# Rotary embedding of the second layer's q/k projection tiles: multiply and half swap split between VectorE and ScalarE, with a new release of the tile's bank

A Trainium2 kernel in raw Bass, reviewed for correctness before it was run.

## The reference

~~~python
import math
import jax, jax.numpy as jnp
from jax import lax
import numpy as np
D_MODEL = 1024
BATCH = 1
SEQ = 512
DEPTH = 2
N_MIXERS = 2
N_DIFF_LAYERS = (DEPTH + 1) // 2
N_SWA_LAYERS = DEPTH // 2
DIFF_HEADS = 8
DIFF_HEAD_DIM = D_MODEL // DIFF_HEADS // 2
DIFF_Q_BLOCK = 128
SWA_Q_HEADS = 16
SWA_KV_HEADS = 4
SWA_GROUP = SWA_Q_HEADS // SWA_KV_HEADS
SWA_HEAD_DIM = D_MODEL // SWA_Q_HEADS
WINDOW = 128
SWA_BLOCK = WINDOW
ROPE_DIM = 64
ROPE_THETA = 10000.0
D_FF = 2816
CONV_WIDTH = 3
PLE_DIM = 256
EPS = 1e-6
def rms_norm(x, g):
    xf = x.astype(jnp.float32)
    y = xf * lax.rsqrt(jnp.mean(xf * xf, axis=-1, keepdims=True) + EPS)
    return (y * g.astype(jnp.float32)).astype(x.dtype)
def rope_tables(positions):
    inv_freq = ROPE_THETA ** (-jnp.arange(0, ROPE_DIM, 2, dtype=jnp.float32) / ROPE_DIM)
    ang = positions.astype(jnp.float32)[..., None] * inv_freq
    return jnp.cos(ang), jnp.sin(ang)
def apply_rope(x, cos, sin):
    xf = x.astype(jnp.float32)
    x1, x2 = jnp.split(xf, 2, axis=-1)
    c, s = cos[:, :, None, :], sin[:, :, None, :]
    return jnp.concatenate([x1 * c - x2 * s, x2 * c + x1 * s], axis=-1).astype(x.dtype)
def diff_attention(h, w_qkv, w_o, lam, subln, cos, sin, layer_idx):
    B, S, _ = h.shape
    H, d = DIFF_HEADS, DIFF_HEAD_DIM
    q, k, v = jnp.split(h @ w_qkv, 3, axis=-1)
    q = apply_rope(q.reshape(B, S, 2 * H, d), cos, sin)
    k = apply_rope(k.reshape(B, S, 2 * H, d), cos, sin)
    v = v.reshape(B, S, H, 2 * d)
    lam_init = 0.8 - 0.6 * math.exp(-0.3 * layer_idx)
    lf = lam.astype(jnp.float32)
    lam_full = jnp.exp(jnp.sum(lf[0] * lf[1])) - jnp.exp(jnp.sum(lf[2] * lf[3])) + lam_init
    scale = d ** -0.5
    nb = S // DIFF_Q_BLOCK
    q_blocks = jnp.moveaxis(q.reshape(B, nb, DIFF_Q_BLOCK, 2 * H, d), 1, 0)
    def one_block(qb):
        s = jnp.einsum('bqhd,bkhd->bhqk', qb, k).astype(jnp.float32) * scale
        pr = jax.nn.softmax(s, axis=-1).reshape(B, H, 2, DIFF_Q_BLOCK, S)
        a = (pr[:, :, 0] - lam_full * pr[:, :, 1]).astype(v.dtype)
        return jnp.einsum('bhqk,bkhe->bqhe', a, v)
    o = lax.map(one_block, q_blocks)
    o = jnp.moveaxis(o, 0, 1).reshape(B, S, H, 2 * d)
    o = rms_norm(o, subln) * (1.0 - lam_init)
    return o.reshape(B, S, H * 2 * d) @ w_o
def windowed_gqa(h, w_qkv, w_o, sinks, cos, sin):
    B, S, _ = h.shape
    Hq, Hkv, G, d, L = SWA_Q_HEADS, SWA_KV_HEADS, SWA_GROUP, SWA_HEAD_DIM, SWA_BLOCK
    nb = S // L
    q, k, v = jnp.split(h @ w_qkv, [Hq * d, Hq * d + Hkv * d], axis=-1)
    q = apply_rope(q.reshape(B, S, Hq, d), cos, sin).reshape(B, nb, L, Hkv, G, d)
    k = apply_rope(k.reshape(B, S, Hkv, d), cos, sin)
    v = v.reshape(B, S, Hkv, d)
    def band(t):
        tp = jnp.pad(t, ((0, 0), (L, L), (0, 0), (0, 0))).reshape(B, nb + 2, L, Hkv, d)
        return jnp.concatenate([tp[:, :-2], tp[:, 1:-1], tp[:, 2:]], axis=2)
    kb, vb = band(k), band(v)
    s = jnp.einsum('bnqhgd,bnchd->bnhgqc', q, kb).astype(jnp.float32) * (d ** -0.5)
    blk = jnp.arange(nb)[:, None, None] * L
    qpos = blk + jnp.arange(L)[None, :, None]
    kpos = blk - L + jnp.arange(3 * L)[None, None, :]
    mask = (jnp.abs(kpos - qpos) <= WINDOW) & (kpos >= 0) & (kpos < S)
    s = jnp.where(mask[None, :, None, None], s, -jnp.inf)
    sink = sinks.astype(jnp.float32).reshape(1, 1, Hkv, G, 1, 1)
    m = jnp.maximum(jnp.max(s, axis=-1, keepdims=True), sink)
    e = jnp.exp(s - m)
    pr = e / (jnp.sum(e, axis=-1, keepdims=True) + jnp.exp(sink - m))
    o = jnp.einsum('bnhgqc,bnchd->bnqhgd', pr.astype(v.dtype), vb).reshape(B, S, Hq * d)
    return o @ w_o
def conv_ffn(h, w_up, conv_w, conv_b, w_down):
    S = h.shape[1]
    u = h @ w_up
    pad = CONV_WIDTH // 2
    up = jnp.pad(u, ((0, 0), (pad, pad), (0, 0)))
    u = sum(up[:, t:t + S] * conv_w[t] for t in range(CONV_WIDTH)) + conv_b
    gate, val = jnp.split(u, 2, axis=-1)
    return (jax.nn.silu(gate) * val) @ w_down
def first_inputs(seed: int = 0) -> dict:
    key = jax.random.key(seed)
    ks = jax.random.split(key, 24)
    D = D_MODEL
    def nrm(k, shape, scale):
        return jax.random.normal(k, shape, jnp.float32) * scale
    return {
        "x": nrm(ks[0], (BATCH, SEQ, D), 1.0),
        "p": nrm(ks[1], (DEPTH, BATCH, SEQ, PLE_DIM), 1.0),
        "positions": jnp.broadcast_to(jnp.arange(SEQ, dtype=jnp.int32), (BATCH, SEQ)),
        "attn_norm": 1.0 + nrm(ks[2], (DEPTH, D), 0.05),
        "ffn_norm": 1.0 + nrm(ks[3], (DEPTH, D), 0.05),
        "ple_norm": 1.0 + nrm(ks[4], (DEPTH, D), 0.05),
        "final_norm": 1.0 + nrm(ks[5], (D,), 0.05),
        "diff_w_qkv": nrm(ks[6], (N_DIFF_LAYERS, D, 3 * D), D ** -0.5),
        "diff_w_o": nrm(ks[7], (N_DIFF_LAYERS, D, D), D ** -0.5),
        "diff_lambda": nrm(ks[8], (N_DIFF_LAYERS, 4, DIFF_HEAD_DIM), 0.1),
        "diff_subln": 1.0 + nrm(ks[9], (N_DIFF_LAYERS, 2 * DIFF_HEAD_DIM), 0.05),
        "swa_w_qkv": nrm(ks[10], (N_SWA_LAYERS, D, (SWA_Q_HEADS + 2 * SWA_KV_HEADS) * SWA_HEAD_DIM), D ** -0.5),
        "swa_w_o": nrm(ks[11], (N_SWA_LAYERS, SWA_Q_HEADS * SWA_HEAD_DIM, D), D ** -0.5),
        "swa_sinks": nrm(ks[12], (N_SWA_LAYERS, SWA_Q_HEADS), 0.5),
        "ffn_w_up": nrm(ks[13], (DEPTH, D, 2 * D_FF), D ** -0.5),
        "ffn_conv_w": nrm(ks[14], (DEPTH, CONV_WIDTH, 2 * D_FF), CONV_WIDTH ** -0.5),
        "ffn_conv_b": nrm(ks[15], (DEPTH, 2 * D_FF), 0.02),
        "ffn_w_down": nrm(ks[16], (DEPTH, D_FF, D), D_FF ** -0.5),
        "ple_w_proj": nrm(ks[17], (DEPTH, PLE_DIM, D), PLE_DIM ** -0.5),
        "ple_w_gate": nrm(ks[18], (DEPTH, D, D), D ** -0.5),
    }
def first_block(x, p, positions, attn_norm, ffn_norm, ple_norm, final_norm,
              diff_w_qkv, diff_w_o, diff_lambda, diff_subln,
              swa_w_qkv, swa_w_o, swa_sinks,
              ffn_w_up, ffn_conv_w, ffn_conv_b, ffn_w_down,
              ple_w_proj, ple_w_gate):
    cos, sin = rope_tables(positions)
    h = x
    for i in range(DEPTH):
        j = i // N_MIXERS
        hn = rms_norm(h, attn_norm[i])
        if i % N_MIXERS == 0:
            mix = diff_attention(hn, diff_w_qkv[j], diff_w_o[j], diff_lambda[j], diff_subln[j], cos, sin, i)
        else:
            mix = windowed_gqa(hn, swa_w_qkv[j], swa_w_o[j], swa_sinks[j], cos, sin)
        h = h + mix
        h = h + conv_ffn(rms_norm(h, ffn_norm[i]), ffn_w_up[i], ffn_conv_w[i], ffn_conv_b[i], ffn_w_down[i])
        gate = jax.nn.sigmoid(rms_norm(h, ple_norm[i]) @ ple_w_gate[i])
        h = h + (p[i] @ ple_w_proj[i]) * gate
    return rms_norm(h, final_norm)
DEPTH_2 = 1
CONV_CH = D_MODEL // 2
CONV_WIDTH_2 = 31
N_HEADS = 8
HEAD_DIM = 64
ATTN_WIDTH = N_HEADS * HEAD_DIM
D_FF_2 = ((8 * D_MODEL // 3 + 255) // 256) * 256
Q_BLOCK = 128
COL_SIZES = (2 * CONV_CH,
             ATTN_WIDTH,
             ATTN_WIDTH,
             ATTN_WIDTH,
             N_HEADS,
             D_MODEL,
             D_MODEL)
IN_COLS = sum(COL_SIZES)
COL_SPLITS = tuple(int(s) for s in np.cumsum(COL_SIZES)[:-1])
def rmsnorm(x, g):
    xf = x.astype(jnp.float32)
    inv = lax.rsqrt(jnp.mean(xf * xf, axis=-1, keepdims=True) + EPS)
    return (xf * inv).astype(x.dtype) * g
def layernorm(x, g, b):
    xf = x.astype(jnp.float32)
    mu = jnp.mean(xf, axis=-1, keepdims=True)
    var = jnp.mean(jnp.square(xf - mu), axis=-1, keepdims=True)
    return ((xf - mu) * lax.rsqrt(var + EPS)).astype(x.dtype) * g + b
def causal_depthwise_conv(a, w, b):
    out = lax.conv_general_dilated(
        a, w[:, None, :], window_strides=(1,), padding=[(CONV_WIDTH_2 - 1, 0)],
        dimension_numbers=("NWC", "WIO", "NWC"), feature_group_count=CONV_CH)
    return out + b
def conformer_conv_branch(a_in, w_dw, b_dw, g_ln, b_ln, w_out):
    a = a_in[..., :CONV_CH] * jax.nn.sigmoid(a_in[..., CONV_CH:])
    a = causal_depthwise_conv(a, w_dw, b_dw)
    a = jax.nn.silu(layernorm(a, g_ln, b_ln))
    return a @ w_out
def forgetting_attention(q, k, v, f_logit, b_forget, g_q, g_k):
    B, S, _ = q.shape
    nb = S // Q_BLOCK
    def heads(t, g):
        t = t.reshape(B, S, N_HEADS, HEAD_DIM)
        if g is not None:
            t = rmsnorm(t, g)
        return t.transpose(0, 2, 1, 3)
    qh, kh, vh = heads(q, g_q), heads(k, g_k), heads(v, None)
    log_f = jax.nn.log_sigmoid(f_logit.astype(jnp.float32) + b_forget.astype(jnp.float32))
    c = jnp.cumsum(log_f, axis=1).transpose(0, 2, 1)
    scale = HEAD_DIM ** -0.5
    q_blocks = qh.reshape(B, N_HEADS, nb, Q_BLOCK, HEAD_DIM).transpose(2, 0, 1, 3, 4)
    c_blocks = c.reshape(B, N_HEADS, nb, Q_BLOCK).transpose(2, 0, 1, 3)
    k_pos = jnp.arange(S)
    def one_block(args):
        qi, ci, i = args
        s = jnp.einsum("bhqd,bhkd->bhqk", qi, kh).astype(jnp.float32) * scale
        s = s + ci[..., :, None] - c[:, :, None, :]
        q_pos = i * Q_BLOCK + jnp.arange(Q_BLOCK)
        s = jnp.where(k_pos[None, :] <= q_pos[:, None], s, -jnp.inf)
        p = jax.nn.softmax(s, axis=-1).astype(vh.dtype)
        return jnp.einsum("bhqk,bhkd->bhqd", p, vh)
    out = lax.map(one_block, (q_blocks, c_blocks, jnp.arange(nb)))
    return out.transpose(1, 0, 3, 2, 4).reshape(B, S, ATTN_WIDTH)
def second_inputs(seed: int = 0) -> dict:
    key = jax.random.key(seed)
    ks = jax.random.split(key, 20)
    f32 = jnp.float32
    def nrm(k, shape, fan_in):
        return jax.random.normal(k, shape, f32) * fan_in ** -0.5
    def gain(k, shape):
        return 1.0 + 0.02 * jax.random.normal(k, shape, f32)
    return {
        "x": jax.random.normal(ks[0], (BATCH, SEQ, D_MODEL), f32),
        "g_mix": gain(ks[1], (DEPTH_2, D_MODEL)),
        "w_in": nrm(ks[2], (DEPTH_2, D_MODEL, IN_COLS), D_MODEL),
        "b_forget": jax.random.uniform(ks[3], (DEPTH_2, N_HEADS), f32, 2.0, 5.0),
        "w_dw": nrm(ks[4], (DEPTH_2, CONV_WIDTH_2, CONV_CH), CONV_WIDTH_2),
        "b_dw": 0.02 * jax.random.normal(ks[5], (DEPTH_2, CONV_CH), f32),
        "g_conv_ln": gain(ks[6], (DEPTH_2, CONV_CH)),
        "b_conv_ln": 0.02 * jax.random.normal(ks[7], (DEPTH_2, CONV_CH), f32),
        "w_conv_out": nrm(ks[8], (DEPTH_2, CONV_CH, D_MODEL), CONV_CH),
        "g_q": gain(ks[9], (DEPTH_2, HEAD_DIM)),
        "g_k": gain(ks[10], (DEPTH_2, HEAD_DIM)),
        "w_attn_out": nrm(ks[11], (DEPTH_2, ATTN_WIDTH, D_MODEL), ATTN_WIDTH),
        "w_out": nrm(ks[12], (DEPTH_2, D_MODEL, D_MODEL), D_MODEL),
        "g_ffn": gain(ks[13], (DEPTH_2, D_MODEL)),
        "w_ffn_in": nrm(ks[14], (DEPTH_2, D_MODEL, 2 * D_FF_2), D_MODEL),
        "w_ffn_out": nrm(ks[15], (DEPTH_2, D_FF_2, D_MODEL), D_FF_2),
    }
def second_block(x, g_mix, w_in, b_forget, w_dw, b_dw, g_conv_ln, b_conv_ln, w_conv_out,
              g_q, g_k, w_attn_out, w_out, g_ffn, w_ffn_in, w_ffn_out):
    for l in range(DEPTH_2):
        h = rmsnorm(x, g_mix[l])
        proj = h @ w_in[l]
        a_in, q, k, v, f_logit, gate_a, gate_b = jnp.split(proj, COL_SPLITS, axis=-1)
        y_conv = conformer_conv_branch(a_in, w_dw[l], b_dw[l], g_conv_ln[l],
                                       b_conv_ln[l], w_conv_out[l])
        y_attn = forgetting_attention(q, k, v, f_logit, b_forget[l], g_q[l], g_k[l]) @ w_attn_out[l]
        merged = jax.nn.sigmoid(gate_a) * y_conv + jax.nn.sigmoid(gate_b) * y_attn
        x = x + merged @ w_out[l]
        h2 = rmsnorm(x, g_ffn[l])
        gu = h2 @ w_ffn_in[l]
        x = x + (jax.nn.silu(gu[..., :D_FF_2]) * gu[..., D_FF_2:]) @ w_ffn_out[l]
    return x
def setup_inputs(seed=0):
    out = dict(first_inputs(seed))
    for name, value in second_inputs(seed + 1).items():
        if name != "x":
            out[name + "_2"] = value
    return out
def reference(
    x, p, positions, attn_norm, ffn_norm, ple_norm, final_norm, diff_w_qkv, diff_w_o,
    diff_lambda, diff_subln, swa_w_qkv, swa_w_o, swa_sinks, ffn_w_up, ffn_conv_w, ffn_conv_b,
    ffn_w_down, ple_w_proj, ple_w_gate, g_mix_2, w_in_2, b_forget_2, w_dw_2, b_dw_2,
    g_conv_ln_2, b_conv_ln_2, w_conv_out_2, g_q_2, g_k_2, w_attn_out_2, w_out_2, g_ffn_2,
    w_ffn_in_2, w_ffn_out_2,
):
    x = first_block(
        x, p, positions, attn_norm, ffn_norm, ple_norm, final_norm, diff_w_qkv, diff_w_o,
        diff_lambda, diff_subln, swa_w_qkv, swa_w_o, swa_sinks, ffn_w_up, ffn_conv_w,
        ffn_conv_b, ffn_w_down, ple_w_proj, ple_w_gate,
    )
    return second_block(
        x, g_mix_2, w_in_2, b_forget_2, w_dw_2, b_dw_2, g_conv_ln_2, b_conv_ln_2, w_conv_out_2,
        g_q_2, g_k_2, w_attn_out_2, w_out_2, g_ffn_2, w_ffn_in_2, w_ffn_out_2,
    )
_drawn_inputs = setup_inputs
def setup_inputs(seed=0):
    import zlib
    import numpy as np
    out = dict(_drawn_inputs(seed))
    spreads = {}
    factors = {'ple_norm': 5.292,
     'swa_sinks': 8.0,
     'ffn_conv_b': 3.106,
     'g_mix_2': 5.589,
     'b_dw_2': 4.161,
     'g_conv_ln_2': 22.287,
     'b_conv_ln_2': 23.206,
     'g_q_2': 8.0,
     'g_k_2': 8.0,
     'g_ffn_2': 10.949}
    for name, (base, spread) in spreads.items():
        noise = np.random.default_rng([zlib.crc32(name.encode()), seed]).standard_normal(out[name].shape)
        drawn = base * np.exp(spread * noise) if base else spread * noise
        out[name] = __import__('jax').numpy.asarray(drawn.astype(out[name].dtype))
    for name, factor in factors.items():
        out[name] = (out[name] * factor).astype(out[name].dtype)
    return out
~~~

## The kernel before

This version passed the check below.

Parts that the change does not touch are left out, as marked.

~~~python
from contextlib import ExitStack
import numpy as np
import concourse.bass as bass
from concourse import mybir
ALU = mybir.AluOpType
ACT = mybir.ActivationFunctionType
F32 = mybir.dt.float32
F32R = mybir.dt.float32r
I32 = mybir.dt.int32
AX = mybir.AxisListType.X
P = 128
T = 512
TB = T // P
D = 1024
KC = D // P
FC = 2816 // P
PARTS = (8, 8, 6)
PART0 = (0, 8, 16)
RING = 4
RAWS = 2
BANKS = 7
EPS = 1e-6
TAPS = 31
CONV = 512
CT = CONV // P
PADW = T + TAPS - 1
LAM_INIT = 0.8 - 0.6 * float(np.exp(-0.3 * 0))
QSCALE = 64.0 ** -0.5
NEG = -1e30
STAGES = [("qk1a", 2, 2), ("v1", 8, 8), ("qk1", 14, 14),
# ... lines 31 to 41 left out
STAGE_BANKS = {"qk1a": (4, 5), "v1": (0, 1, 2, 3, 6, 2, 3, 0), "qk1": (1, 0), "o1a": (0, 1),
# ... lines 43 to 54 left out
SLABS = _s
assert SLABS % RING == 0
JOIN = ([("gate", m) for m in range(6)] + [("conv", 0), ("gate", 6), ("gate", 7)]
        + [("conv", q) for q in range(1, 4)])
JOIN_SLAB, JOIN_TILE = {}, {}
# ... lines 60 to 63 left out
PCOLS = {}
# ... lines 65 to 71 left out
NPAR = _c
CCOLS = {}
# ... lines 74 to 78 left out
NCON = _c
# ... lines 80 to 118 left out
def qk3(t):
    return ("qk3a", 0, t) if t < 2 else ("qk3", 0, t - 2)
def tile_of(stage, i, j):
    banks = STAGE_BANKS.get(stage, (0, 1, 2, 3))
    bank = banks[j % len(banks)]
    earlier = sum(banks[t % len(banks)] == bank for t in range(j))
    return bank, BEFORE[stage][bank] + earlier + i
def build(nc, xT, pT, posd, wts, par, con, lamd, outT):
    ctx = ExitStack()
    with ctx:
        def sb(name, shape, dt=F32):
            return ctx.enter_context(nc.sbuf_tensor(name, shape, dt))
        def sem(name):
            return ctx.enter_context(nc.semaphore(name))
# ... lines 133 to 135 left out
        X = sb("X", [P, KC, T])
# ... lines 137 to 142 left out
        R = sb("R", [P, T])
# ... lines 144 to 147 left out
        AR = sb("AR", [P, 9344])
# ... lines 149 to 172 left out
        PS = ctx.enter_context(nc.psum_tensor("PS", [P, 8, T], F32))
# ... lines 174 to 185 left out
        def ccon(name, a=0, b=None):
            o, e = CCOLS[name]
            return con_sb[:, o + a:(e if b is None else o + b)]
        def f32(a):
            return a.bitcast(F32)
# ... lines 191 to 195 left out
        ones = one.broadcast_to((P, P))
        rC, rS = ar(0)[:, 0, :], ar(512)[:, 0, :]
        swap, qraw = ar(1024, 2), ar(2048, 2)
        prob = ar(3072, 4)
        OA = ar(5120, 8)
        us, cv, av = ar(0, 4), ar(2048, 4), ar(4096, 2)
        PT = ar(8192, 2)
        gt, gu, pp = ar(0, 2), ar(1024, 2), ar(4096, 8)
        atmp, prob3, qraw3, OA3 = ar(0, 6), ar(0, 4), ar(2048, 2), ar(3072, 4)
        G, t3, t6 = ar(0, 8), ar(4096, 2), ar(4096, 6)
        apad = AR[:, 5120:5120 + CT * PADW].rearrange("p (c t) -> p c t", c=CT)
        cvo = ar(7296, 4)
        frow = AR[0:8, 3072:3072 + 3 * T].rearrange("p (n t) -> p n t", n=3)
        angs = ar(5120, 6)
        raw_ready = [sem(f"raw_ready{n}") for n in range(RAWS)]
        hi_ready = sem("hi_ready")
        lo_ready = sem("lo_ready")
        slab_done = sem("slab_done")
        tile_free = [sem(f"tile_free{n}") for n in range(BANKS)]
        par_in, con_in, pos_in, lam_in, p_in = (
            sem("par_in"), sem("con_in"), sem("pos_in"), sem("lam_in"), sem("p_in"))
        x_in = [sem(f"x_in{n}") for n in range(4)]
        consts_ready, swapped_ready = sem("consts_ready"), sem("swapped_ready")
        trig_ready = sem("trig_ready")
        sq_ready, sq_used = sem("sq_ready"), sem("sq_used")
        xhi_ready, x_split = sem("xhi_ready"), sem("x_split")
        ss_done, root_ready, r_ready = sem("ss_done"), sem("root_ready"), sem("r_ready")
        rcol_ready, rspread = sem("rcol_ready"), sem("rspread")
        vhi_ready, pad_ready = sem("vhi_ready"), sem("pad_ready")
        sin_ready, exchanged = sem("sin_ready"), [sem(f"exchanged{n}") for n in range(2)]
        swap_ready, rope_ready, qhi_ready, q_ready = (
            sem("swap_ready"), sem("rope_ready"), sem("qhi_ready"), sem("q_ready"))
        score_done, max_ready, exp_ready, prob_ready = (
            sem("score_done"), sem("max_ready"), sem("exp_ready"), sem("prob_ready"))
        trans_done, pthi_ready, pt_ready, pv_done, o_ready = (
            sem("trans_done"), sem("pthi_ready"), sem("pt_ready"), sem("pv_done"), sem("o_ready"))
        osq_ready, osum_done, oroot_ready, orinv_ready = (
            sem("osq_ready"), sem("osum_done"), sem("oroot_ready"), sem("orinv_ready"))
        ovar_ready, half_done = sem("ovar_ready"), sem("half_done")
        obc_done, onorm_ready, ohi_ready, o_split = (
            sem("obc_done"), sem("onorm_ready"), sem("ohi_ready"), sem("o_split"))
        mid_ready, conv_done, silu_ready, act_ready, ahi_ready, act_split = (
            sem("mid_ready"), sem("conv_done"), sem("silu_ready"), sem("act_ready"),
            sem("ahi_ready"), sem("act_split"))
        phi_ready, p_split = sem("phi_ready"), sem("p_split")
        sig_ready = sem("sig_ready")
        sdiff_ready, sink_ready = sem("sdiff_ready"), sem("sink_ready")
        ple_added = sem("ple_added")
        mixc_ready = sem("mixc_ready")
        asig_ready, a_ready, taps_done = sem("asig_ready"), sem("a_ready"), sem("taps_done")
        mean_done, cen_ready, csq_ready, var_done, croot_ready, cn_ready = (
# ... lines 247 to 258 left out
        NORMS = ["attn0", "ffn0", "ple0", "attn1", "ffn1", "ple1", "final", "mix", "ffn2"]
        SPLITS = [n for n in NORMS if n != "mix"]
        GAIN = {"attn0": ("attn_norm", 0), "attn1": ("attn_norm", 8), "ffn0": ("ffn_norm", 0),
                "ffn1": ("ffn_norm", 8), "ple0": ("ple_norm", 0), "ple1": ("ple_norm", 8),
                "final": ("both", 0), "ffn2": ("g_ffn", 0)}
        BUF = {"attn0": 0, "ffn0": 1, "ple0": 1, "attn1": 0, "ffn1": 1, "ple1": 1, "final": 0, "ffn2": 0}
        TAPS_A_TILE = 5
        TAPS_A_STEP = (3, 3, 2, 1)
        ABUF = {0: 0, 1: 0, 2: 1}
        PAIRS = {1: 8, 2: 8, 3: 4}
# ... lines 269 to 284 left out
        GROUP = 2
# ... lines 286 to 294 left out
        PROJ = {1: "qk1", 2: "kq2", 3: "qk3"}
        AHEAD = {1: 1, 2: 2, 3: 1}
        HP = {1: 1, 2: 2, 3: 2}
        BATCHES = ((0, 4), (4, 6), (6, 8))
        OSUMS = {5: 0, 9: 1, 13: 2, 17: 3, 23: 4, 25: 5, 30: 6}
        OVARS = {17: 0, 25: 1}
        OROOTS = {18: 0, 26: 1}
        SPREAD = {19: 0, 20: 1, 21: 2, 22: 3, 27: 4, 28: 5}
        OHIGH = {24: (0, 1), 25: (2, 3), 28: (4,), 29: (5,)}
        OLOW = {25: (0, 1), 26: (2, 3), 29: (4,), 30: (5,)}
        OTILE = {26: 0, 27: 1, 28: 2, 29: 3, 30: 4, 31: 5}
        OSPLIT = {29: (0, 1, 2), 30: (3, 4), 31: (5, 6)}
        BEGUN = {1: {-1: 0}, 2: {-2: 0, -1: 1}, 3: {-2: 2, -1: 3}}
        NPROJ = {1: 14, 2: 8, 3: 8}
# ... lines 309 to 315 left out
        def spread_bank(h):
            return 6 if h < 6 else 4 + h % 2
        def finished(kind, g):
            if g < 0:
                return BEGUN[kind].get(g)
            p = piece(kind, g)
            return p[0] if p and p[1] == p[2] - 1 else None
        def probs(kind):
            return prob3 if kind == 3 else prob
        def place_of(kind, t):
            if kind == 1:
                return t + 2, (t // 2 + 1) % 2, t % 2
# ... lines 328 to 347 left out
        def _(sp):
# ... lines 349 to 354 left out
            def exchange(n):
                sp.wait_ge(sin_ready, n - 1)
                sp.wait_ge(rope_ready, n - 1)
                for to, of in ((0, 32), (32, 0), (64, 96), (96, 64)):
                    sp.dma_start(swap[to:to + 32, n % 2, :], qraw[of:of + 32, n % 2, :])\
# ... lines 360 to 368 left out
            for m in range(KC):
                bank, before = tile_of("down2.2", m // 4, m % 4)
                sp.wait_ge(tile_free[bank], before + 2)
                sp.dma_start(outT[:, m, :], X[:, m, :]).then_inc(out_stored, 16)
            sp.wait_ge(out_stored, 16 * KC)
# ... lines 374 to 383 left out
        def _(pe):
# ... lines 385 to 392 left out
            def open_tile(stage, i, j):
                bank, before = tile_of(stage, i, j)
                pe.wait_ge(tile_free[bank], before + 1)
                return PS[:, bank, :]
            def tile(stage, i, j, hi, lo, nk, ready=None, halfway=None):
# ... lines 398 to 490 left out
            def first_pair(stage, norm, meanwhile=None):
                hi, lo, ready = split_of(norm)
                for k in range(KC):
# ... lines 494 to 496 left out
                    for t in range(2):
# ... lines 498 to 504 left out
                        if k == KC - 1:
                            last.then_inc(slab_done, 1 + (t == 1 and meanwhile is not None))
            def all_values(kind):
                stage = f"v{kind}"
                for t in range(4, 8) if kind == 1 else range(4):
                    bank, before = tile_of(stage, 0, t)
                    pe.wait_ge(tile_free[bank], before + 2)
            def scores(kind, g):
                j, qb = g // 4, g % 4
# ... lines 514 to 520 left out
                if qb == 0:
                    pe.wait_ge(q_ready, QT0[kind] + {1: 2 * j + 2, 2: 2 if j == 0 else j + 3,
                                                     3: 2 * j + 2}[kind])
                    if kind == 3 and j == 0:
                        pe.wait_ge(cc_ready, 1)
                outs = []
                for s in range(2):
# ... lines 528 to 531 left out
                    if kind == 2 and g == 1 and s == 1:
                        bank, before = tile_of("kq2", 0, 0)
                        pe.wait_ge(tile_free[bank], before + 2)
                    rows, cols = slice(64 * s, 64 * s + 64), slice(qb * P, qb * P + P)
                    keys = slice(first * P, (first + nb) * P)
# ... lines 537 to 747 left out
            pe.wait_ge(p_split, 5)
            pe.wait_ge(tile_free[6], 3)
            for k in range(KC):
                last = mm3(PS[0:8, 6, :], wfhi[:, 8 * k:8 * k + 8], wflo[:, 8 * k:8 * k + 8],
# ... lines 752 to 815 left out
        def _(act):
# ... lines 817 to 826 left out
            def freed(stage, i, j):
                bank, before = tile_of(stage, i, j)
                act.wait_ge(tile_free[bank], before + 2)
            def square_and_high(norm, m, slot):
                n = NORMS.index(norm)
                c = KC * n + m
                if norm in GAIN:
                    name, col = GAIN[norm]
                    act.activation(chunks(Bhi[BUF[norm]])[:, m, :], X[:, m, :], ACT.Copy,
                                   scale=gain(name, col, m)).then_inc(xhi_ready, 1)
                if not (n == 0 and m < 2):
                    act.wait_ge(sq_used, c - 1)
                act.activation(sq[:, slot, :], X[:, m, :], ACT.Square).then_inc(sq_ready, 1)
# ... lines 840 to 853 left out
            def residual(stage, norm, last=False):
                if norm:
                    act.wait_ge(r_ready, NORMS.index(norm))
                def body(i):
                    for j in range(4):
                        used(stage, i, j, not (last and i == 1))
                        if norm:
                            freed(stage, i, j)
                            square_and_high(norm, 4 * i + j, j % 2)
                rounds(2, body)
            def values(stage, halves, slabs, width):
                for hf in halves:
# ... lines 866 to 871 left out
                        act.wait_ge(rcol_ready, 1 + NORMS.index({"v1": "attn0", "v2": "attn1", "v3": "mix"}[stage]))
                        if stage != "v1":
                            act.wait_ge(pad_ready, {"v2": 4, "v3": 8}[stage])
                    for t in range(TB):
                        bank, _ = tile_of(stage, 0, hf * TB + t)
                        if stage == "v1":
                            outs = [(Bhi[1][:, :].rearrange("p (k n) -> p k n", k=TB)
                                     [:, t, hf * T:hf * T + T], PS[:, bank, :])]
                        else:
                            outs = padded(stage, Bhi, PS[:, bank, 0:width], t)
                        for out, src in outs:
                            col = (mixc if stage == "v3" else rcol)[:, t:t + 1]
                            last = act.activation(out, src, ACT.Copy, scale=col)
                        last.then_inc(vhi_ready, 1)
            def swap_halves(stage, t, n):
                if stage not in ("qk1a", "kq2a"):
                    used(stage, 0, t)
                bank, _ = tile_of(stage, 0, t)
                if n >= 2:
                    act.wait_ge(rope_ready, n - 1)
                for to, of in ((0, 32), (32, 0), (64, 96), (96, 64)):
                    last = act.activation(swap[to:to + 32, n % 2, :], PS[of:of + 32, bank, :], ACT.Copy)
                last.then_inc(swap_ready, 1)
            def q_high(n, b, which):
                act.wait_ge(rope_ready, n + 1)
                act.activation(qkhi[:, b, which, :], qraw[:, n % 2, :], ACT.Copy,
                               scale=(QSCALE, 1.0)[which]).then_inc(qhi_ready, 1)
            def exps(kind, g):
                for s in range(2):
                    n = SC0[kind] + 2 * g + s
                    nb = band(kind, g % 4)[1]
                    act.wait_ge(max_ready, n + 1)
                    if g >= 2:
                        act.wait_ge(trans_done, PB0[kind] + HP[kind] * (g - 2)
                                    + (s + 1 if HP[kind] == 2 else 1))
                    total = sum1[:, g:g + 1] if kind == 1 and s == 0 else rsum[:, n % 4:n % 4 + 1]
                    act.activation(probs(kind)[:, 2 * (g % 2) + s, 0:nb * P],
                                   PS[:, score_bank(kind, n), 0:nb * P], ACT.Exp,
                                   bias=nmax[:, n % 4:n % 4 + 1], accum_out=total)\
                       .then_inc(exp_ready, 1)
                if kind == 2:
                    c = (SC0[2] + 2 * g) % 4
                    act.wait_ge(sdiff_ready, g + 1)
                    act.activation(rsum[:, 4 + c:6 + c], sdiff[:, c:c + 2], ACT.Exp)\
# ... lines 916 to 942 left out
            def attention(kind):
# ... lines 944 to 949 left out
                for g in range(steps):
                    begun, halfway = finished(kind, g - 1), finished(kind, g - 2)
                    if g + 1 < steps:
                        exps(kind, g + 1)
                    if kind == 3 and begun is not None:
                        head_square(begun)
                    if kind == 3 and halfway is not None:
# ... lines 957 to 985 left out
            def output_high(src, c):
                hi = pthi[:, c, :] if src is OA3 else chunks(Bhi[0])[:, c, :]
                act.wait_ge(o_ready, (OP0[3] if src is OA3 else OP0[2]) + c + 1)
                act.activation(hi, src[:, c, :], ACT.Copy).then_inc(ohi_ready, 1)
            def feed_forward(l, last=False):
# ... lines 991 to 1021 left out
            def embedding(l, nxt):
                for q in range(2):
                    used(f"pp{l}", 0, q)
                    for m in range(4):
                        bank, _ = tile_of(f"pp{l}", 0, 4 * q + m)
                        act.activation(pp[:, 4 * q + m, :], PS[:, bank, :], ACT.Copy)\
                           .then_inc(tile_free[bank], 1)
                root(f"ple{l}")
                act.wait_ge(r_ready, NORMS.index(nxt))
# ... lines 1031 to 1130 left out
            def head_square(t):
                act.wait_ge(rope_ready, QT0[3] + t + 1)
                if t >= 2:
                    act.wait_ge(hsum_done, t - 1)
# ... lines 1135 to 1142 left out
            def head_high(t):
                _, b, u = place_of(3, t)
                bank, before = tile_of(*qk3(t))
                act.wait_ge(tile_free[bank], before + 2)
                act.activation(qkhi[:, b, u, :], qraw3[:, u, :], ACT.Copy, scale=gs[:, 1 + u:2 + u])\
                   .then_inc(qhi_ready, 1)
            for t in range(2):
                used(*qk3(t))
# ... lines 1151 to 1219 left out
        def _(dve):
            own = Own(dve, dve_step)
            tt, stt, ts = dve.tensor_tensor, dve.scalar_tensor_tensor, dve.tensor_scalar
            def done(stage, i, j):
                dve.wait_ge(slab_done, slab_of(stage, i, j)[0] + 1)
            def scaled(out, stage, i, j):
                bank, _ = tile_of(stage, i, j)
                tt(out, PS[:, bank, :], R[:, :], ALU.mult).then_inc(tile_free[bank], 1)
            def low(norm, m):
                if norm in GAIN:
# ... lines 1230 to 1235 left out
            def add_square(norm, m, slot):
                c = KC * NORMS.index(norm) + m
                dve.wait_ge(sq_ready, c + 1)
                tt(acc[:, :], acc[:, :], sq[:, slot, :], ALU.add).then_inc(sq_used, 1)
                dve.wait_ge(sq_used, c + 1)
            def low_and_add(norm, m, slot):
# ... lines 1242 to 1259 left out
            def residual(stage, norm):
                if norm:
                    clear_sum()
                def body(i):
                    for j in range(4):
                        m = 4 * i + j
                        done(stage, i, j)
                        bank, before = tile_of(stage, i, j)
                        tt(X[:, m, :], X[:, m, :], PS[:, bank, :], ALU.add)\
                            .then_inc(tile_free[bank], 1)
                        if norm:
                            low_and_add(norm, m, j % 2)
                rounds(2, 0, body)
            def values_low(stage, halves, width):
                n0 = {"v1": 0, "v2": 2 * TB, "v3": 3 * TB}[stage]
                for hf in halves:
                    for t in range(TB):
                        bank, _ = tile_of(stage, 0, hf * TB + t)
                        dve.wait_ge(vhi_ready, n0 + hf * TB + t + 1)
                        if stage == "v1":
# ... lines 1280 to 1286 left out
                        for q, (out, src, hi) in enumerate(parts):
                            col = (mixc if stage == "v3" else rcol)[:, t:t + 1]
                            ins = stt(out, src, col, f32(hi), ALU.mult, ALU.subtract)
                            if q == 0 and len(parts) == 2:
                                own.step(ins)
                        ins.then_inc(tile_free[bank], 1)
            def zero_padding(stage):
                nh = 4 if stage == "v2" else 8
                for b in (Bhi[1], Blo[1]):
                    v = b[:, 0:TB * nh * P].rearrange("p (k two c) -> p k two c", two=2, c=P)
                    for u in range(2):
                        dve.memset(f32(v[:, :, u, 64 - 64 * u:P - 64 * u]), 0.0).then_inc(pad_ready, 1)
            def rope(stage, t, n):
                bank, before = tile_of(stage, 0, t)
                b = n % 2
                dve.wait_ge(swap_ready, n + 1 if n < 2 else n - QT0[2] + 3)
                if n >= 2:
                    dve.wait_ge(q_ready, n - 1)
                    dve.wait_ge(qhi_ready, n - 1)
                tt(qraw[:, b, :], PS[:, bank, :], rC, ALU.mult).then_inc(tile_free[bank], 1)
                own.step(tt(swap[:, b, :], swap[:, b, :], rS, ALU.mult))
                own.wait()
                dve.wait_ge(tile_free[bank], before + 2)
                tt(qraw[:, b, :], qraw[:, b, :], swap[:, b, :], ALU.add).then_inc(rope_ready, 1)
            def rope_sin(t):
                n = t + 2
                done("qk1", 0, t)
                bank, _ = tile_of("qk1", 0, t)
                dve.wait_ge(q_ready, n - 1)
                dve.wait_ge(qhi_ready, n - 1)
                tt(qraw[:, n % 2, :], PS[:, bank, :], rS, ALU.mult).then_inc(sin_ready, 1)
            def rope_add(t):
                n, b = t + 2, t % 2
                bank, before = tile_of("qk1", 0, t)
                dve.wait_ge(exchanged[b], 64 * (n // 2))
                tt(qraw[:, b, :], PS[:, bank, :], rC, ALU.mult).then_inc(tile_free[bank], 1)
                dve.wait_ge(tile_free[bank], before + 2)
                tt(qraw[:, b, :], qraw[:, b, :], swap[:, b, :], ALU.subtract).then_inc(rope_ready, 1)
            def q_low(n, b, which):
                dve.wait_ge(qhi_ready, n + 1)
                stt(qklo[:, b, which, :], qraw[:, n % 2, :], (QSCALE, 1.0)[which],
                    f32(qkhi[:, b, which, :]), ALU.mult, ALU.subtract).then_inc(q_ready, 1)
            def maxima(kind, g):
                nb = band(kind, g % 4)[1]
                for s in range(2):
                    n = SC0[kind] + 2 * g + s
# ... lines 1333 to 1350 left out
            def normalise(kind, g):
# ... lines 1352 to 1355 left out
                if kind == 2:
                    dve.wait_ge(sink_ready, g + 1)
                    own.step(tt(rsum[:, c:c + 2], rsum[:, c:c + 2], rsum[:, 4 + c:6 + c], ALU.add))
                    own.wait()
                if kind == 1:
# ... lines 1361 to 1365 left out
                    stt(pr[:, b + 1, :], pr[:, b + 1, :], rinv[:, c:c + 1], pr[:, b, :],
                        ALU.mult, ALU.add).then_inc(prob_ready, 1)
                else:
                    own.step(dve.reciprocal(rinv[:, c:c + 2], rsum[:, c:c + 2]))
# ... lines 1370 to 1391 left out
            def output_variance(b):
                c = slice(4 * BATCHES[b][0], 4 * BATCHES[b][1])
                own.step(stt(epsq[:, c], sum1[:, c], EPS, sum1[:, c], ALU.mult, ALU.mult))
                dve.wait_ge(osum_done, BATCHES[b][1])
                own.wait()
                stt(epsq[:, c], PS[:, 6, c], 1.0 / P, epsq[:, c], ALU.mult, ALU.add)\
                    .then_inc(ovar_ready, 1)
            def add_half(stage, m):
                if m % 2:
                    done(stage, 0, m // 2)
                else:
                    dve.wait_ge(half_done, m // 2 + (5 if stage == "o1b" else 1))
                bank, _ = tile_of(stage, 0, m)
                tt(X[:, m, :], X[:, m, :], PS[:, bank, :], ALU.add).then_inc(tile_free[bank], 1)
            def output_low(src, c):
                hi, lo = ((pthi[:, c, :], ptlo[:, c, :]) if src is OA3 else
                          (chunks(Bhi[0])[:, c, :], chunks(Blo[0])[:, c, :]))
                dve.wait_ge(ohi_ready, OP0[3 if src is OA3 else 2] + c + 1)
                tt(lo, src[:, c, :], f32(hi), ALU.subtract).then_inc(o_split, 1)
            def attention(kind):
                steps = 4 * PAIRS[kind]
                if kind == 2:
                    maxima(kind, 1)
                if kind == 3:
                    maxima(kind, 0)
                    head_norm(2)
                if kind > 1:
                    normalise(kind, 0)
                for g in range(steps):
                    begun, halfway = finished(kind, g - 1), finished(kind, g - 2)
                    if kind == 3 and g and halfway is not None:
                        head_inverse(halfway)
                    if g + AHEAD[kind] < steps:
                        maxima(kind, g + AHEAD[kind])
                    if kind == 3:
                        taps(TAPS_A_STEP[g % 4])
                    if kind == 2 and begun is not None:
                        rope(PROJ[kind], begun, place_of(kind, begun)[0])
                    if kind < 3 and halfway is not None:
                        q_low(*place_of(kind, halfway))
                    if kind == 3 and begun is not None:
                        head_scaled(begun)
                    if kind == 3 and halfway is not None:
                        if g:
                            head_norm(halfway)
                        head_low(halfway)
                    if kind == 1:
                        for h in OLOW.get(g, ()):
                            normed_low(h)
                    if g + 1 < steps:
                        normalise(kind, g + 1)
                    if kind == 1 and begun is not None:
                        rope_add(begun)
                    prob_low(kind, g)
                    if kind == 1 and finished(1, g) is not None:
                        rope_sin(finished(1, g))
                    if kind == 1:
                        if g in OVARS:
                            output_variance(OVARS[g])
                        if g in OROOTS:
                            invert_output_root(OROOTS[g])
                        if g in SPREAD:
                            norm_output(SPREAD[g])
                        if g in OTILE:
                            add_half("o1a", OTILE[g])
                    if kind == 2:
                        for c in OSPLIT.get(g, ()):
                            output_low(OA, c)
            def feed_forward(l):
                factor(f"ffn{l}")
                n0 = l * FC
                for p, n in enumerate(PARTS):
                    stage = f"up{l}.{p}"
                    def body(i):
                        for pair in range(2):
                            q = PART0[p] + 2 * i + pair
                            for u in range(2):
                                done(stage, i, 2 * pair + u)
                                scaled(us[:, 2 * pair + u, :], stage, i, 2 * pair + u)
                            if l < 2:
                                for u in range(2):
                                    c, x = cv[:, 2 * pair + u, :], us[:, 2 * pair + u, :]
                                    dve.wait_ge(mid_ready, 2 * (n0 + q) + u + 1)
                                    own.step(stt(c[:, 1:T], x[:, 0:T - 1], conv_w[:, l, 0, u, bass.ds(q, 1)],
                                                 c[:, 1:T], ALU.mult, ALU.add))
                                    own.wait()
                                    stt(c[:, 0:T - 1], x[:, 1:T], conv_w[:, l, 2, u, bass.ds(q, 1)],
                                        c[:, 0:T - 1], ALU.mult, ALU.add).then_inc(conv_done, 1)
                                dve.wait_ge(conv_done, 2 * (n0 + q) + 2)
                            dve.wait_ge(silu_ready, n0 + q + 1)
                            if l < 2:
                                g, v = us[:, 2 * pair, :], cv[:, 2 * pair + 1, :]
                            else:
                                g, v = cv[:, 2 * pair, :], us[:, 2 * pair + 1, :]
                                bank, before = tile_of(stage, i, 2 * pair + 1)
                                dve.wait_ge(tile_free[bank], before + 2)
                            own.wait()
                            tt(av[:, pair, :], g, v, ALU.mult).then_inc(act_ready, 1)
# ... lines 1490 to 1503 left out
            def embedding(l, nxt):
                factor(f"ple{l}")
                clear_sum()
                for m in range(KC + 2):
# ... lines 1508 to 1510 left out
                    if 1 <= m <= KC:
# ... lines 1512 to 1514 left out
                        own.wait()
                        tt(X[:, c, :], X[:, c, :], PS[:, 7, :], ALU.add).then_inc(ple_added, 1)
                    if m >= 2:
                        dve.wait_ge(ple_added, KC * l + m - 1)
                        low_and_add(nxt, m - 2, m % 2)
            for b in range(BANKS):
                dve.memset(credit[:, b:b + 1], 0.0).then_inc(tile_free[b], 1)
            own.step(dve.memset(f32(cc[:, :]), 0.0))
            dve.memset(eps[:, :], EPS).then_inc(consts_ready, 1)
# ... lines 1524 to 1541 left out
            A = angs
            MAGIC = 1.5 * 2.0 ** 23
# ... lines 1544 to 1563 left out
            own.wait()
            own.step(ts(A[:, 2, :], A[:, 2, :], -1.0, np.pi / 2, ALU.mult, ALU.add))
            dve.wait_ge(lam_in, 16)
            L = AR[:, 4096:4096 + 256].rearrange("p (a b c) -> p a b c", a=2, b=2)
            M = AR[:, 4608:4608 + 128].rearrange("p (a c) -> p a c", a=2)
            own.step(tt(M, L[:, :, 0, :], L[:, :, 1, :], ALU.mult))
            own.wait()
            dve.tensor_reduce(lam[:, 0:2], M, AX, ALU.add).then_inc(consts_ready, 1)
            factor("attn0")
            dve.wait_ge(trig_ready, 3)
            own.step(tt(lam[:, 4:5], lam[:, 3:4], lam[:, 2:3], ALU.subtract))
            own.wait()
            own.step(ts(lam[:, 5:6], lam[:, 4:5], -LAM_INIT, None, ALU.add))
            own.step(ts(gs[:, 0:1], cpar("subln"), 1.0 - LAM_INIT, None, ALU.mult))
            own.step(ts(gs[:, 1:2], cpar("g_q"), QSCALE, None, ALU.mult))
# ... lines 1579 to 1581 left out
            def rope_tables():
                own.step(tt(rC, cosT[:, :], R[:, :], ALU.mult))
                own.step(tt(rS, sinT[:, :], R[:, :], ALU.mult))
                own.wait()
            rope_tables()
            for t in range(2):
                rope("qk1a", t, t)
            for t in range(2):
                q_low(t, 0, t)
# ... lines 1591 to 1597 left out
            output_variance(2)
            invert_output_root(2)
            add_half("o1a", 7)
            for h in (6, 7):
                norm_output(h)
            for h in (6, 7):
                normed_low(h)
            clear_sum()
            for m in range(KC):
                add_half("o1b", m)
                low_and_add("ffn0", m, m % 2)
            feed_forward(0)
            embedding(0, "attn1")
            zero_padding("v2")
            factor("attn1")
            rope_tables()
            for t in range(2):
                rope("kq2a", t, QT0[2] + t)
            for t in range(2):
                q_low(QT0[2] + t, 0, 1 - t)
            values_low("v2", (0,), 256)
            maxima(2, 0)
            rope("kq2", 0, QT0[2] + 2)
            attention(2)
            output_low(OA, 7)
            residual("o2", "ffn1")
            feed_forward(1)
            embedding(1, "final")
            own.step(dve.memset(apad[:, :, 0:TAPS - 1], 0.0))
            dve.wait_ge(phi_ready, 5)
            tt(wflo[:, :], cpar("w_f", 0, KC * 8), f32(wfhi[:, :]), ALU.subtract).then_inc(p_split, 1)
            own.step(dve.memset(R[:, :], 0.0))
            own.wait()
            for m in range(KC):
                c = KC * NORMS.index("mix") + m
                dve.wait_ge(sq_ready, c + 1)
                tt(R[:, :], R[:, :], sq[:, m % 2, :], ALU.add).then_inc(sq_used, 1)
                dve.wait_ge(sq_used, c + 1)
            def mix_factors():
                dve.wait_ge(ss_done, NORMS.index("mix") + 1)
                own.step(ts(mixc[:, 0:TB], PS[:, 7, TB:2 * TB], 1.0 / D, None, ALU.mult))
                own.step(ts(mixc[:, TB:2 * TB], PS[:, 7, 0:TB], 1.0 / D, EPS, ALU.mult, ALU.add))
                own.wait()
                stt(mixc[:, 0:TB], mixc[:, TB:2 * TB], EPS, mixc[:, 0:TB], ALU.mult, ALU.add)\
                    .then_inc(mixc_ready, 1)
                dve.wait_ge(root_ready, NORMS.index("mix") + 1)
# ... lines 1644 to 1654 left out
            def taps(n):
                for _ in range(min(n, len(queue))):
# ... lines 1657 to 1659 left out
                    if w == 0:
                        ins = ts(out, src, k, cpar("b_dw", c), ALU.mult, ALU.add)
                    else:
                        dve.wait_ge(dve_tap[c], w)
                        ins = stt(out, src, k, out, ALU.mult, ALU.add)
                    if w == TAPS - 1:
                        ins.then_inc(taps_done, 1)
                    else:
                        ins.then_inc(dve_tap[c], 1)
            def gate_a(q):
                b = 3 * (q % 2)
                dve.wait_ge(asig_ready, q + 1)
                bank, before = tile_of("a3", 0, 2 * q)
                dve.wait_ge(tile_free[bank], before + 2)
                tt(apad[:, q, TAPS - 1:], atmp[:, b, :], atmp[:, b + 2, :], ALU.mult)\
                    .then_inc(a_ready, 1)
# ... lines 1676 to 1685 left out
            def head_scaled(t):
                done(*qk3(t))
                bank, _ = tile_of(*qk3(t))
                if t >= 2:
                    dve.wait_ge(q_ready, QT0[3] + t - 1)
                tt(qraw3[:, t % 2, :], PS[:, bank, :], R[:, :], ALU.mult).then_inc(rope_ready, 1)
            dve.wait_ge(f_done, 1)
            own.step(tt(frow[:, 0, :], PS[0:8, 6, :], R[0:8, :], ALU.mult))
# ... lines 1694 to 1713 left out
            def head_norm(t):
                bank, _ = tile_of(*qk3(t))
                dve.wait_ge(hspread, t + 1)
                dve.wait_ge(rope_ready, QT0[3] + t + 1)
                tt(qraw3[:, t % 2, :], qraw3[:, t % 2, :], PS[:, bank, :], ALU.mult)\
                    .then_inc(tile_free[bank], 1)
            def head_low(t):
                _, b, u = place_of(3, t)
                dve.wait_ge(qhi_ready, QT0[3] + t + 1)
                stt(qklo[:, b, u, :], qraw3[:, u, :], gs[:, 1 + u:2 + u], f32(qkhi[:, b, u, :]),
                    ALU.mult, ALU.subtract).then_inc(q_ready, 1)
            head_scaled(1)
            taps(6)
# ... lines 1727 to 1752 left out
            def gate_attention(q):
                done("ao3", 0, q)
                for m in (2 * q, 2 * q + 1):
                    bank, _ = tile_of("ao3", 0, m)
                    tt(G[:, m, :], G[:, m, :], PS[:, bank, :], ALU.mult).then_inc(tile_free[bank], 1)
            for q in range(4):
                gate_attention(q)
# ... lines 1760 to 1765 left out
            def join_conv(q):
                done("gc3", 0, JOIN_SLAB["conv", q])
                for u in range(2):
# ... lines 1769 to 1771 left out
                    t = t6[:, m % 6, :]
                    tt(t, t, PS[:, bank, :], ALU.mult).then_inc(tile_free[bank], 1)
                    dve.wait_ge(tile_free[bank], before + 2)
                    tt(G[:, m, :], G[:, m, :], t, ALU.add).then_inc(a_ready, 1)
                for u in range(2):
                    m = 2 * q + u
# ... lines 1778 to 1915 left out
def kernel(**inputs):
# ... lines 1917 to 1931 left out
    args = [nc.dram_tensor(f"in_{name}", a.shape, mybir.dt.from_np(a.dtype), kind="ExternalInput").ap()
            for name, a in arrays.items()]
    out = nc.dram_tensor("out_0", (P, KC, T), F32, kind="ExternalOutput").ap()
# ... lines 1935 to 1939 left out
~~~

## The change

The rotation of each "kq2" tile used to wait until ScalarE had copied the swapped halves out of PSUM, and only then did VectorE begin its cosine product. The change issues the cosine product as soon as the projection is finished (`rope_cos`), so that it can run beside ScalarE's swap copies, and leaves only the sine product and the sum for later (`rope_end`). ScalarE's last copy waits for the cosine product and then releases the bank, so one increment of `tile_free` still stands for both readers. This takes a full-width VectorE operation off the path between the swap and the finished q/k tile.

~~~diff
--- before.py
+++ after.py
@@ -221,8 +221,9 @@
         xhi_ready, x_split = sem("xhi_ready"), sem("x_split")
         ss_done, root_ready, r_ready = sem("ss_done"), sem("root_ready"), sem("r_ready")
         rcol_ready, rspread = sem("rcol_ready"), sem("rspread")
         vhi_ready, pad_ready = sem("vhi_ready"), sem("pad_ready")
+        cos_ready = sem("cos_ready")
         sin_ready, exchanged = sem("sin_ready"), [sem(f"exchanged{n}") for n in range(2)]
         swap_ready, rope_ready, qhi_ready, q_ready = (
             sem("swap_ready"), sem("rope_ready"), sem("qhi_ready"), sem("q_ready"))
         score_done, max_ready, exp_ready, prob_ready = (
@@ -889,10 +890,12 @@
                 bank, _ = tile_of(stage, 0, t)
                 if n >= 2:
                     act.wait_ge(rope_ready, n - 1)
                 for to, of in ((0, 32), (32, 0), (64, 96), (96, 64)):
+                    if to == 96 and stage == "kq2":
+                        act.wait_ge(cos_ready, t + 1)
                     last = act.activation(swap[to:to + 32, n % 2, :], PS[of:of + 32, bank, :], ACT.Copy)
-                last.then_inc(swap_ready, 1)
+                last.then_inc(tile_free[bank] if stage == "kq2" else swap_ready, 1)
             def q_high(n, b, which):
                 act.wait_ge(rope_ready, n + 1)
                 act.activation(qkhi[:, b, which, :], qraw[:, n % 2, :], ACT.Copy,
                                scale=(QSCALE, 1.0)[which]).then_inc(qhi_ready, 1)
@@ -1307,8 +1310,23 @@
                 own.step(tt(swap[:, b, :], swap[:, b, :], rS, ALU.mult))
                 own.wait()
                 dve.wait_ge(tile_free[bank], before + 2)
                 tt(qraw[:, b, :], qraw[:, b, :], swap[:, b, :], ALU.add).then_inc(rope_ready, 1)
+            def rope_cos(t):
+                n = QT0[2] + 2 + t
+                done("kq2", 0, t)
+                bank, _ = tile_of("kq2", 0, t)
+                dve.wait_ge(q_ready, n - 1)
+                dve.wait_ge(qhi_ready, n - 1)
+                tt(qraw[:, n % 2, :], PS[:, bank, :], rC, ALU.mult).then_inc(cos_ready, 1)
+            def rope_end(t):
+                n, b = QT0[2] + 2 + t, t % 2
+                bank, before = tile_of("kq2", 0, t)
+                dve.wait_ge(tile_free[bank], before + 2)
+                own.step(tt(swap[:, b, :], swap[:, b, :], rS, ALU.mult))
+                own.wait()
+                dve.wait_ge(cos_ready, t + 1)
+                tt(qraw[:, b, :], qraw[:, b, :], swap[:, b, :], ALU.add).then_inc(rope_ready, 1)
             def rope_sin(t):
                 n = t + 2
                 done("qk1", 0, t)
                 bank, _ = tile_of("qk1", 0, t)
@@ -1410,8 +1428,9 @@
                 tt(lo, src[:, c, :], f32(hi), ALU.subtract).then_inc(o_split, 1)
             def attention(kind):
                 steps = 4 * PAIRS[kind]
                 if kind == 2:
+                    rope_cos(1)
                     maxima(kind, 1)
                 if kind == 3:
                     maxima(kind, 0)
                     head_norm(2)
@@ -1425,9 +1444,9 @@
                         maxima(kind, g + AHEAD[kind])
                     if kind == 3:
                         taps(TAPS_A_STEP[g % 4])
                     if kind == 2 and begun is not None:
-                        rope(PROJ[kind], begun, place_of(kind, begun)[0])
+                        rope_end(begun)
                     if kind < 3 and halfway is not None:
                         q_low(*place_of(kind, halfway))
                     if kind == 3 and begun is not None:
                         head_scaled(begun)
@@ -1442,8 +1461,10 @@
                         normalise(kind, g + 1)
                     if kind == 1 and begun is not None:
                         rope_add(begun)
                     prob_low(kind, g)
+                    if kind == 2 and finished(2, g) is not None:
+                        rope_cos(finished(2, g))
                     if kind == 1 and finished(1, g) is not None:
                         rope_sin(finished(1, g))
                     if kind == 1:
                         if g in OVARS:
@@ -1615,10 +1636,11 @@
                 rope("kq2a", t, QT0[2] + t)
             for t in range(2):
                 q_low(QT0[2] + t, 0, 1 - t)
             values_low("v2", (0,), 256)
+            rope_cos(0)
             maxima(2, 0)
-            rope("kq2", 0, QT0[2] + 2)
+            rope_end(0)
             attention(2)
             output_low(OA, 7)
             residual("o2", "ffn1")
             feed_forward(1)
~~~

## The check

The check is the build for the chip, then a run in the instruction-level simulator with its race detector on. The run must end, and the outputs must be finite and agree with the reference within bounds. The ways it can end:

A. it passes
B. a data race: two accesses to the same memory (SBUF, PSUM or DRAM) that nothing orders, a PSUM bank conflict among them
C. a semaphore race: a wait that different increments can meet, or an increment or clear that is not ordered with a wait and can change what the wait sees
D. deadlock or hang: instructions wait on each other for ever, whether the build finds the cycle, the simulator stops, or the run times out
E. NaN or inf turns up in an output or on the way
F. wrong values: finite, but they differ from the reference by more than the check allows
G. a read of memory that was never written or still holds another tile's data, or an access out of bounds
H. the build refuses the kernel: no space, an operand or instruction that the hardware rules do not allow, or a check of the builder such as low-precision accumulation
I. the chip stops the program with an error

## The review, before the run

**Two engines on one PSUM bank (least trusted).** `rope_cos(t)` waits for `done("kq2", 0, t)`, `q_ready` and `qhi_ready`. It then reads `PS[:, bank, :]`, which is all 128 partitions and so all four quadrants. ScalarE's `swap_halves` begins after `used(stage, 0, t)` and `rope_ready >= n - 1`. It copies from partitions 32, 0, 96 and 64 of the same bank.

The new wait, `if to == 96 and stage == "kq2": act.wait_ge(cos_ready, t + 1)`, stands before the fourth copy only. The first three copies, from quadrants 1, 0 and 3, have no order against `rope_cos` in either direction. VectorE no longer waits for the swap, and ScalarE waits for `cos_ready` too late.

The old `rope` waited for `swap_ready` before its PSUM read, so the two never met. Both are reads, so no byte is corrupted in the ordinary sense. However, the Trainium skill's "PSUM — Partial Sum Buffer" page counts a ScalarE read against a VectorE read of one bank and quadrant as a collision, with wrong data and an error. A detector that orders accesses per bank will report this for every one of the 8 tiles. One that looks only at read/write pairs will not. Waiting for `cos_ready` before the first copy would remove the overlap.

**Release of the bank.** The fourth copy follows `cos_ready`, and ScalarE finishes its copies in order. Its `tile_free[bank]` increment therefore follows both readers. There is one increment per tile, as before, so `before + 1` in `open_tile` and `before + 2` in `rope_end` keep their meaning. The PE wait in `scores` for group 1, `s == 1`, on `tile_of("kq2", 0, 0)` also still covers both reads. Safe.

**`swap_ready`.** The VectorE wait is `n - QT0[2] + 3`. With 2 tiles of "qk1a" before it, "kq2a" asks for 3 and 4, and those increments remain. In the code shown, "kq2" no longer waits on it. Safe.

**`swap` buffer.** ScalarE writes slot `n % 2` after `rope_ready >= n - 1`, which is the sum of tile `n - 2`. `rope_end` reads it after `tile_free >= before + 2`. `QT0[2]` is 16, so `t % 2` and `n % 2` agree. Safe.

**`qraw` buffer.** `rope_cos(t)` needs `q_ready` and `qhi_ready` at `QT0[2] + t + 1`, so tile `t - 2` has been split. For t = 0 and 1, the two "kq2a" `q_low` calls already give 18, against 17 and 18 needed. For t = 2, `q_low` of tile 0 comes at g = 0; for t = 3, that of tile 1 comes at g = 1. Both precede the corresponding `rope_cos` at the end of its step. The read-after-write on `qraw` in `rope_end` is closed by `cos_ready >= t + 1`, and the one on `swap` by `own.wait()`.

**Deadlock.** In the loop, `rope_cos(finished(2, g))` follows `prob_low(2, g)`, and `rope_end` of that tile comes one step later. ScalarE's swap, if it stays in the step where the old `rope` consumed it, needs a cosine product from the end of VectorE's previous step. Besides its own waits for `done`, `q_ready` and `qhi_ready`, that product needs `exps` and transposes which ScalarE and PE have already issued. `AHEAD[2]` is 2, so the maximum that `exps(g + 1)` needs is one step older. At the start, `rope_cos(0)` and `rope_cos(1)` move ahead of `maxima(2, 0)` and `maxima(2, 1)`, and those tiles are begun before step 0. No cycle is visible, though the PE and ScalarE call sites are partly left out.

**Numerics and shapes.** The cosine product, sine product and sum are the same, with the same operands and dtypes. Nothing is read before it is written. One more semaphore is no concern.

Chances: A 0.37, B 0.52, C 0.03, D 0.05, E 0.00, F 0.01, G 0.01, H 0.01, I 0.00.

Forecast: B.

## The result

The version failed with a data race.

~~~text
PsumBankConflict: PSUM bank conflict (core 0): DVE READ(PS) and the earlier Activation READ(PS) both use PSUM bank 1, partitions 0-31, and nothing orders them: the earlier instruction is Activation instruction #481 and engine DVE is only synchronized with Activation instructions through #478. Two engines may not access one 2048-byte PSUM bank within the same 32-partition quadrant at the same time, reads included and whether or not their bytes overlap (here partitions 0-31 on Activation and 0-127 on DVE): the bank is one single-ported RAM per partition and the hardware does not arbitrate. On trn2 the NEFF runs to completion and NRT reports TRAINIUM_NC_ERROR_TYPE_PSUM_COLLISION (NRT_EXEC_COMPLETED_WITH_ERR, code 1004), a colliding read can return corrupted data and a colliding Activation or DVE write is mostly dropped; measured for every pairing of a PE write, an Activation read or write and a DVE read or write in one block, clean across quadrants and across banks. Order the two with a semaphore wait, or put them on different banks. (neuron-cc's scheduler fences such pairs, in a pass concourse does not run; Tile serializes the accesses to each PSUM bank.)
Prior Instruction I-11341 : ACT Activation out=[dt.float32@AR_set+300032:[[9344, 32], [1, 512]]] in=[dt.float32@PS_set+512:[[4096, 32], [1, 512]], 0, 1, 0] func=ActivationFunctionType.Copy 
Current Instruction I-14909 : DVE TensorTensor wait:S[qhi_ready]>=17 out=[dt.float32@AR_set+2048:[[9344, 128], [1, 512]]] in=[dt.float32@PS_set+512:[[4096, 128], [1, 512]], dt.float32@AR_set:[[9344, 128], [1, 512]]] op=AluOpType.mult  update:S[cos_ready]++1
~~~

## Why

**The fault.** Two engines read one PSUM bank with nothing between them. VectorE's read is in `rope_cos`: `tt(qraw[:, n % 2, :], PS[:, bank, :], rC, ALU.mult).then_inc(cos_ready, 1)`, over all 128 partitions. ScalarE's reads are the four copies in `swap_halves`. In order, the pairs are `((0, 32), (32, 0), (64, 96), (96, 64))`, each written as destination, source.

The only new order from VectorE to ScalarE is `if to == 96 and stage == "kq2":` with `act.wait_ge(cos_ready, t + 1)`. It covers the last copy alone, which reads partitions 64-95. The three before it, from partitions 32-63, 0-31 and 96-127, are free to run beside the product. In the other direction, `rope_cos` waits for `done("kq2", 0, t)`, `q_ready` and `qhi_ready`, and none of these comes from the copies. The old `rope` had that order: `dve.wait_ge(swap_ready, ...)` stood before its PSUM product.

**Placing the message.** The current instruction waits for `qhi_ready` 17 and raises `cos_ready`, so it is a `rope_cos` with `n - 1 = 17`, that is `n = 18`. The first layer has 2 tiles of "qk1a" and 14 of "qk1", so `QT0[2]` is 16 and `t = n - 18 = 0`. Its output at column 2048 is slot 0 of `qraw = ar(2048, 2)`, which agrees. Its input at offset 512 is bank 1 of `PS`.

The prior instruction reads bank 1 at partitions 0-31. Its output offset 300032 is 32 × 9344 + 1024: partition 32, column 1024, slot 0 of `swap`. That is the pair `(32, 0)`, the second copy in the list, and it has no `cos_ready` wait. The tool says VectorE is synchronized with ScalarE only through instruction #478, while this copy is #481. Both sides are reads, and the message says that reads count.

**The repair.** No repaired version is shown. The smallest one, not run, moves the wait ahead of all four copies:

`if stage == "kq2":`
`    act.wait_ge(cos_ready, t + 1)`
`for to, of in ((0, 32), (32, 0), (64, 96), (96, 64)):`

The increment of `cos_ready` sits on the product itself, so each copy then starts after VectorE's read is complete. That removes the overlap itself and is not a way of quieting the checker. It adds no new dependence on another engine: the same call already waits for the same value, and the copies moved behind it signal nothing that `rope_cos` needs. The price is that the product no longer runs beside the first three copies.

The rest of the change does not cause this message. The release through `tile_free[bank]` on the last copy follows both readers. `rope_end` waits for it before it uses `swap`, and for `cos_ready` before it adds into `qraw`.

**Not settled.** The message names tile 0 and one copy. In the code printed, the other two early copies and the later "kq2" tiles have no direct wait either, but ScalarE's call sites are left out and no report shows them. Whether anything further fails once this is repaired, including the parts of the schedule left out here, is not known.

## On a chip

Yes, if the two reads overlap in time: by the Trainium skill's "PSUM — Partial Sum Buffer" page, a ScalarE read beside a VectorE read of one bank and quadrant raises `PSUM_COLLISION`, ends with status 1004 and mostly returns wrong data. The tool message gives the same error and status for a NEFF on trn2, and says that a colliding read can return corrupted data. Whether these two instructions would overlap on a given run is not shown.

## The review in hindsight

The forecast was right. The deciding step was to test the new wait against each of the four copies, where the review found that "The first three copies, from quadrants 1, 0 and 3, have no order against `rope_cos` in either direction." The tool names the copy from quadrant 0, against the `rope_cos` of tile 0.

"Both are reads, so no byte is corrupted in the ordinary sense" can be taken of the bytes stored in PSUM, and the next sentence rightly adds that the data read can be wrong. The one reason given that favours the 0.37 left on a pass is the doubt whether a detector counts read against read. The rule cited in that same paragraph already counted it, so the doubt deserved less weight.

## What to carry to other kernels

When a serial chain is split so that two engines read one PSUM tile, check the order between the two reads, bank by bank and quadrant by quadrant. Two reads of one bank and quadrant by ScalarE and VectorE that nothing orders are a conflict, as a read and a write are. A wait before the last of several instructions orders only that one of them, so it can make the release of the bank correct and still leave the earlier instructions unordered. When a wait is removed from a consumer, list every pair of accesses that it ordered, and find what orders each pair now.
